# A change to a kernel

A Trainium2 kernel in raw Bass. Each change is traced through the code before it is run; then its result is given, and at the end why.

## The inputs

From the reference program:

~~~python
D_MODEL = 1024
BATCH = 1
SEQ = 2048
DEPTH = 2
A_EXPAND = 2
A_WIDTH = A_EXPAND * D_MODEL
A_GROUPS = 8
A_GROUP_DIM = A_WIDTH // A_GROUPS
CHUNK = 128
HEAD_DIM = 64
Q_HEADS = D_MODEL // HEAD_DIM
KV_HEADS = 2
Q_PER_KV = Q_HEADS // KV_HEADS
WINDOW = 128
ROPE_THETA = 10000.0
EPS = 1e-6
kernel_name = "yoco_gmlp_swa_sink_hybrid"
_drawn_inputs = setup_inputs
def setup_inputs(seed: int = 0) -> dict:
    key = jax.random.key(seed)
    ks = jax.random.split(key, 24)
    na = DEPTH // 2
    nb = DEPTH - na
    D = D_MODEL
    f32 = jnp.float32
    nrm = lambda k, shape, s: jax.random.normal(k, shape, f32) * s
    x = nrm(ks[0], (BATCH, SEQ, D), 1.0)
    c = nrm(ks[1], (BATCH, D), 1.0)
    positions = jnp.broadcast_to(jnp.arange(SEQ, dtype=jnp.int32)[None, :], (BATCH, SEQ))
    return {
        "x": x,
        "c": c,
        "positions": positions,
        "a_norm": 1.0 + nrm(ks[2], (na, D), 0.02),
        "a_ada_w": nrm(ks[3], (na, D, 3 * D), 0.5 * D ** -0.5),
        "a_ada_b": nrm(ks[4], (na, 3 * D), 0.01),
        "a_w_in": nrm(ks[5], (na, D, 3 * A_WIDTH), D ** -0.5),
        "a_ln_g": 1.0 + nrm(ks[6], (na, A_WIDTH), 0.02),
        "a_ln_b": nrm(ks[7], (na, A_WIDTH), 0.02),
        "a_w_s": nrm(ks[8], (na, A_GROUPS, CHUNK, CHUNK), CHUNK ** -0.5),
        "a_b_s": 1.0 + nrm(ks[9], (na, A_GROUPS, CHUNK), 0.02),
        "a_w_out": nrm(ks[10], (na, A_WIDTH, D), A_WIDTH ** -0.5),
        "kv_norm": 1.0 + nrm(ks[11], (D,), 0.02),
        "w_kv": nrm(ks[12], (D, 2 * KV_HEADS * HEAD_DIM), D ** -0.5),
        "b_norm": 1.0 + nrm(ks[13], (nb, D), 0.02),
        "b_ada_w": nrm(ks[14], (nb, D, 3 * D), 0.5 * D ** -0.5),
        "b_ada_b": nrm(ks[15], (nb, 3 * D), 0.01),
        "b_w_in": nrm(ks[16], (nb, D, 2 * Q_HEADS * HEAD_DIM), D ** -0.5),
        "b_sinks": nrm(ks[17], (nb, Q_HEADS), 0.5),
        "b_w_out": nrm(ks[18], (nb, Q_HEADS * HEAD_DIM, D), (Q_HEADS * HEAD_DIM) ** -0.5),
        "final_norm": 1.0 + nrm(ks[19], (D,), 0.02),
    }
def setup_inputs(seed=0):
    import zlib
    import numpy as np
    out = dict(_drawn_inputs(seed))
    spreads = {}
    factors = {'a_norm': 8.0,
     'a_ada_b': 8.0,
     'a_ln_g': 25.585,
     'a_ln_b': 24.779,
     'a_b_s': 8.0,
     'kv_norm': 25.763,
     'b_norm': 25.378,
     'b_ada_b': 8.0,
     'b_sinks': 64.0,
     'final_norm': 7.924}
    for name, (base, spread) in spreads.items():
        noise = np.random.default_rng([zlib.crc32(name.encode()), seed]).standard_normal(out[name].shape)
        drawn = base * np.exp(spread * noise) if base else spread * noise
        out[name] = __import__('jax').numpy.asarray(drawn.astype(out[name].dtype))
    for name, factor in factors.items():
        out[name] = (out[name] * factor).astype(out[name].dtype)
    return out
~~~

## The kernel

This version passes the check below. Parts that the changes do not touch are left out, as marked.

~~~python
import concourse.bass as bass
from concourse import mybir
from contextlib import ExitStack
F32 = mybir.dt.float32
F32R = mybir.dt.float32r
I32 = mybir.dt.int32
U32 = mybir.dt.uint32
ALU = mybir.AluOpType
ACT = mybir.ActivationFunctionType
AXIS_X = mybir.AxisListType.X
P = 128
D = 1024
SEQ = 2048
WIDTH = 2 * D
KT = D // P
T = 512
NG = SEQ // T
NC = T // P
GROUPS = 8
GD = WIDTH // GROUPS
FT = WIDTH // P
HEAD = 64
HEADS = D // HEAD
KVH = 2
# ... lines 25 to 33 left out
PI_BELOW = 3.1415925
# ... lines 35 to 37 left out
STEPS = 16
# ... lines 39 to 50 stand in the diff
    return kv, block, 4 * (2 * kv + st % 2)
def yoco_kernel(nc, x, c, positions, a_norm, a_ada_w, a_ada_b, a_w_in, a_ln_g, a_ln_b, a_w_s, a_b_s,
# ... lines 53 to 55 left out
    with ctx:
        base = (nc.sbuf_base + 63) // 64 * 64
        ctx.enter_context(nc.sbuf_tensor("arena", [P, (nc.sbuf_bytes_remaining - 256) // 4], F32))
        limit = nc.sbuf_top
        here = [base]
        K = 1024
# ... lines 62 to 65 left out
        def place(name, at, shape, dt):
            return nc.alloc_sbuf_tensor_at(name, [P] + shape, dt, offset=at)
        raw_at, whi_at, late_at = region(16 * K), region(16 * K), region(16 * K)
        h0_at, r1_at, r2_at, vy_at, x1_at = (region(16 * K), region(32 * K), region(32 * K),
                                             region(32 * K), region(16 * K))
        vyh_at = vy_at + 16 * K
# ... lines 72 to 87 left out
        gu = place("gu", gt + 4 * K, [2, T], F32)
        wz = place("wz", gt + 8 * K, [2, T], F32)
# ... lines 90 to 99 stand in the diff
        xt = place("xt", vy_at, [KT, T], F32)
        ob = place("ob", vy_at, [KT, T], F32)
        fn = place("fn", late_at, [D], F32)
        bt = place("bt", late_at + 4 * K, [2, 512], F32)
        hfx = place("hfx", late_at + 8 * K, [2, T], F32)
        junk = place("junk", late_at + 12 * K, [D], F32)
        xn = place("xn", vyh_at, [2, D], F32)
        xs = place("xs", r1_at, [NC, D], F32)
        cs = place("cs", vyh_at, [2, T], F32)
# ... lines 109 to 115 stand in the diff
        dst = place("dst", region(4 * K), [NC, KVH, P], F32R)
        vf = place("vf", region(2560), [5, P], F32)
        wst = place("wst", region(4 * K), [GROUPS, P], F32)
        rs = place("rs", region(4 * K), [GROUPS * P], F32)
        bsh = place("bsh", region(4 * K), [GROUPS * P], F32)
        gate_a = place("gate_a", region(4 * K), [D], F32)
        gate_b = place("gate_b", region(4 * K), [D], F32)
        ident = place("ident", region(512), [P], F32)
        ot_at = region(1024)
        ot = place("ot", ot_at, [2, P], F32)
        ones = place("ones", ot_at, [P], F32)
# ... lines 127 to 137 left out
        sinks, nsinks = small("sinks", HEADS), small("nsinks", HEADS)
        sc = small("sc", KT)
        sct = small("sct", KT)
        ga, sa, gb, sb_ = small("ga", KT), small("sa", KT), small("gb", KT), small("sb", KT)
        lngh, lnbh = small("lngh", FT), small("lnbh", FT)
# ... lines 143 to 145 left out
        ssq1, r1, r1t = small("ssq1", NC), small("r1", NC), small("r1t", NC)
# ... lines 147 to 153 left out
        freq, fexp, fbase, sign = small("freq", 1), small("fexp", 1), small("fbase", 1), small("sign", 1)
        assert used[0] <= small_at + SMALL
        assert here[0] <= limit, (here[0], limit)
        ps = ctx.enter_context(nc.psum_tensor("ps", [P, 4096], F32))
        def bank(b, n=512, at=0):
            return ps[:, 512 * b + at:512 * b + at + n]
        tables = nc.dram_tensor("rope_tables", [NG, P, 2, T], F32).ap()
        per = {}
        def sem(name, per_group=0):
            s = ctx.enter_context(nc.semaphore(name))
            per[name] = per_group
            return s
        def at(name, i, k):
            return per[name] * i + k
        raw_in = [sem(f"raw_in{q}", 16 * (UNITS // 2 + GROUPS)) for q in range(4)]
        kv_in = sem("kv_in", 16)
# ... lines 170 to 176 stand in the diff
        xt_full = sem("xt_full", 8)
        mix_full = sem("mix_full", 16)
        t1_full = sem("t1_full", 8)
# ... lines 180 to 183 left out
        x_sq, h_hi = sem("x_sq", 1), sem("h_hi", 8)
        v_gelu, u_gelu, z_tanh, y_hi = sem("v_gelu", 16), sem("u_gelu", 16), sem("z_tanh", 16), sem("y_hi", 16)
        x1_sq, x1_norm, kvn_hi, kv_copied = (sem("x1_sq", 4), sem("x1_norm", 4), sem("kvn_hi", 8),
                                             sem("kv_copied", 4))
        xt_copied = sem("xt_copied", 8)
        v_hi, d_hi, hb_hi, k_hi, k_dup = (sem("v_hi", 1), sem("d_hi", 1), sem("hb_hi", 8), sem("k_hi", 1),
# ... lines 190 to 193 left out
        sin_done = sem("sin_done")
        w_lo, kv_scaled, kv_split = sem("w_lo", 2 * UNITS), sem("kv_scaled", 1), sem("kv_split", 1)
        pool_pro, pool_mask = sem("pool_pro"), sem("pool_mask")
# ... lines 197 to 203 stand in the diff
        x1_ready, kvn_lo = sem("x1_ready", 4), sem("kvn_lo", 8)
        shifted, d_f, vd_lo, hb_f, hb_lo = (sem("shifted", 1), sem("d_f", 1), sem("vd_lo", 1), sem("hb_f", 8),
                                            sem("hb_lo", 8))
        rope_read, roped, k_lo, q_lo = sem("rope_read", 9), sem("roped", 9), sem("k_lo", 1), sem("q_lo", 8)
        m_ready, r_ready, o_done = sem("m_ready", 16), sem("r_ready", 16), sem("o_done", 16)
# ... lines 209 to 215 stand in the diff
            with eng.Fori(1, NG) as i:
# ... lines 217 to 229 left out
        def h_tile(kt, hl):
            return h_low[:, kt, hl, :] if kt < 4 else h_high[:, kt - 4, hl, :]
        @block.sync
        def _(sp):
# ... lines 234 to 265 left out
            def group(i):
                first = isinstance(i, int)
                def v_slab(j):
                    for ku in range(2):
                        if isinstance(j, int) and j == 0:
                            continue
                        unit(i, U_V // 2 + j, ku,
                             lambda kt: [wa[:, 4 * ku + kt:4 * ku + kt + 2, bass.ds(WIDTH + 512 * j, 512)]])
# ... lines 274 to 287 stand in the diff
                    .then_inc(x1_in, 16)
# ... lines 289 to 299 left out
                sp.wait_ge(piece_done, pieces(i, U_UZ + 15, 8))
                sp.dma_start(kv_raw[:], wkv).then_inc(kv_in, 16)
                with sp.Fori(1, 4) as k:
                    a_out_units(k)
                def b_units(s, after_last):
                    for ku in range(2):
                        unit(i, U_Q // 2 + s, ku,
                             lambda kt: [wb[:, 4 * ku + kt:4 * ku + kt + 2, bass.ds(512 * s, 512)]], after_last=after_last)
# ... lines 308 to 314 stand in the diff
                for k in range(2):
# ... lines 316 to 342 left out
        def _(pool):
# ... lines 344 to 376 left out
            def lo(i, half, p, halves=(0, 1)):
                for hh in halves:
                    rows_ = slice(2 * hh, 2 * hh + 2)
                    pool.wait_ge(w_hi, at("w_hi", i, 2 * (2 * half + p) + hh + 1))
                    g.tensor_tensor(wlo[p][:, rows_], raw[p][:, rows_], whi[p][:, rows_].bitcast(F32),
                                    ALU.subtract).then_inc(w_lo, 1)
# ... lines 383 to 393 left out
            def group(i):
# ... lines 395 to 421 left out
                for st in range(STEPS + 2):
                    if st >= 2:
# ... lines 424 to 427 left out
                        g.tensor_tensor(pt[:, k % 2, 2:4].rearrange("p a (h q) -> p (a h) q", h=4),
                                        pt[:, k % 2, 0:2].bitcast(F32).rearrange("p a (h q) -> p (a h) q", h=4),
                                        keep[:, None, :].broadcast_to([P, 8, P]), ALU.mult).then_inc(pt_masked, 1)
                    if st < STEPS:
                        pool.wait_ge(r_ready, at("r_ready", i, st + 1))
# ... lines 433 to 447 stand in the diff
                    lo(i + 1, 0, 1)
# ... lines 449 to 458 left out
        def _(act):
# ... lines 460 to 474 left out
            def hi(i, half, p, extra=0, halves=(0, 1)):
                for hh in halves:
                    rows_ = slice(2 * hh, 2 * hh + 2)
                    arrived = raw_in[2 * p + hh]
                    act.wait_ge(arrived, at(arrived_name(p, hh), i, 16 * (half + 1 + extra)))
                    s.activation(whi[p][:, rows_], raw[p][:, rows_], ACT.Copy).then_inc(w_hi, 1)
# ... lines 481 to 484 left out
            def x_squares(n):
                for cnk in range(NC):
# ... lines 487 to 489 left out
                    last = squares(xs, ssq, cnk)
# ... lines 491 to 503 stand in the diff
                    act.wait_ge(roped, at("roped", i, n - 1))
                for q in range(4):
                    o = 32 * (q ^ 1)
                    last = s.activation(zb[32 * q:32 * q + 32, 2 * (n % 2), :], ps[o:o + 32, 512 * b:512 * b + 512],
                                        ACT.Copy)
                last.then_inc(swapped, 1)
# ... lines 510 to 529 left out
            def group(i):
                first = isinstance(i, int)
                def v_slab(j, extra=0):
                    hi(i, j + 1, 0, extra=extra)
                    for cnk in range(NC):
                        act.wait_ge(piece_done, pieces(i, U_V + 2 * j + 1, 2 * cnk + 2))
                        dst = vy[:, bass.ds(2048 * j, 2048)].rearrange("p (g c n) -> p g c n", g=2, c=NC)
                        s.activation(dst[:, :, cnk, :], bank(4 + cnk).rearrange("p (g n) -> p g n", g=2),
                                     ACT.Gelu_apprx_tanh).then_inc(v_gelu, 1)
                    hi(i, j + 1, 1, extra=extra)
# ... lines 540 to 549 stand in the diff
                    v_slab(3, 1)
                def uz_slab(g, peeled, units=True):
# ... lines 552 to 555 left out
                    for ft in range(2):
                        act.wait_ge(piece_done, pieces(i, U_UZ + 2 * g + 1, 2 * ft + 2))
                        s.activation(gu[:, ft, :], bank(ft), ACT.Gelu_apprx_tanh).then_inc(u_gelu, 1)
                    for ft in range(2):
                        act.wait_ge(piece_done, pieces(i, U_UZ + 2 * g + 1, 2 * ft + 6))
                        s.activation(wz[:, ft, :], bank(2 + ft), ACT.Tanh, scale=0.5).then_inc(z_tanh, 1)
                    if units:
                        hi(i, U_UZ // 2 + 1 + g, 1, extra=g + 2)
                def y_round(ku):
                    if ku == 1:
                        act.wait_ge(piece_done, pieces(i, U_UZ + 15, 8))
                    elif ku >= 2:
                        act.wait_ge(piece_done, pieces(i, U_AO + 2 * ku - 3, 8))
                    for t in range(4):
# ... lines 570 to 575 stand in the diff
                hi(i, 12, 0, extra=8)
# ... lines 577 to 581 left out
                hi(i, 13, 1, extra=8)
# ... lines 583 to 590 stand in the diff
                def x1_squares(cnk):
# ... lines 592 to 603 stand in the diff
                        s.activation(xt[:, 4 * hh:4 * hh + 4, P * cnk:P * cnk + P],
# ... lines 605 to 609 left out
                def copy_kv(cnk):
                    act.wait_ge(kv_full, at("kv_full", i, cnk + 1))
# ... lines 612 to 631 stand in the diff
                    s.activation(hb[:, kt, 0, :], zb[:, kt % 2, :], ACT.Copy).then_inc(hb_hi, 1)
# ... lines 633 to 648 stand in the diff
                s.activation(ks[64:P, 1, 0, P:5 * P], zb[64:P, 1, :], ACT.Copy).then_inc(k_hi, 1)
# ... lines 650 to 655 left out
                    .then_inc(k_dup, 1)
# ... lines 657 to 662 stand in the diff
                for st in range(STEPS + 3):
                    if 2 <= st <= STEPS + 1:
# ... lines 665 to 668 left out
                        s.activation(pt[:, k % 2, 0, :], bank(6), ACT.Copy).then_inc(pt_hi, 1)
# ... lines 670 to 678 left out
                    if st >= 3:
# ... lines 680 to 685 left out
                        s.activation(ot[64:P], low[:, :, 1, :], ACT.Copy).then_inc(o_low, 1)
                    for what, n in Q_AT_STEP.get(st, ()):
                        q_do[what](i, n)
                    for n in Z_AT_STEP.get(st, ()):
# ... lines 690 to 697 stand in the diff
                if first:
                    x_squares(1)
# ... lines 700 to 706 stand in the diff
                    h_round(i + 1)
# ... lines 708 to 722 left out
        def _(dve):
# ... lines 724 to 726 left out
            dve.wait_ge(pe_pro, 1)
            v.tensor_copy(vec[:], bank(0, ROWS)).then_inc(dve_pro, 1)
# ... lines 729 to 731 left out
            dve.wait_ge(act_pro, 1)
# ... lines 733 to 746 stand in the diff
                    dve.drain()
                    dve.wait_ge(ada_in[n % 4], 16 * (n // 4 + 1))
                    if kt == 0:
                        if piece >= 1:
                            dve.wait_ge(ada_mm, piece)
                        v.tensor_scalar(acc[:], adw[:, n % 4, :], sc[:, 0:1], None, ALU.mult) \
                            .then_inc(ada_used, 1)
                    else:
                        v.scalar_tensor_tensor(acc[:], adw[:, n % 4, :], sc[:, kt:kt + 1], acc[:],
                                               ALU.mult, ALU.add).then_inc(ada_used, 1)
# ... lines 757 to 762 left out
            def x_scale(n):
                dve.wait_ge(x_rstd, at("x_rstd", n, 1))
# ... lines 765 to 780 stand in the diff
            ada_sum(0)
            x_scale(0)
# ... lines 783 to 794 stand in the diff
                    dve.drain()
                    v.tensor_scalar(tab[:, 2, :], tab[:, 1, :], MAGIC, None, ALU.add)
                    dve.drain()
                    v.tensor_scalar(tab[:, 1, :], tab[:, 2, :], -MAGIC, None, ALU.add)
                    dve.drain()
                    v.scalar_tensor_tensor(tab[:, 2, :], tab[:, 1, :], -C1, tab[:, 0, :], ALU.mult, ALU.add)
                    dve.drain()
                    v.scalar_tensor_tensor(tab[:, 2, :], tab[:, 1, :], -C2, tab[:, 2, :], ALU.mult, ALU.add)
                    dve.drain()
                    v.scalar_tensor_tensor(tab[:, 2, :], tab[:, 1, :], -C3, tab[:, 2, :], ALU.mult, ALU.add)
# ... lines 805 to 814 stand in the diff
                dve.wait_ge(swapped, at("swapped", i, n + 1))
                v.tensor_tensor(whole, bank(b), cs[:, 0, :], ALU.mult).then_inc(rope_read, 1)
                v.tensor_tensor(other, other, cs[:, 1, :], ALU.mult)
                dve.drain()
                v.tensor_tensor(whole, whole, other, ALU.add).then_inc(roped, 1)
# ... lines 820 to 841 left out
            def group(i):
                first = isinstance(i, int)
# ... lines 844 to 848 left out
                if first:
                    for j in range(4):
# ... lines 851 to 863 stand in the diff
                    dve.wait_ge(piece_done, pieces(i, 0, 0))
                    dve.nop(nofuse=True)
                dve.drain()
                for cnk in range(NC):
                    last = v.bn_aggr(mv[:, cnk, :], stats[:, cnk].rearrange("p j s -> p (j s)"))
                last.then_inc(v_mean, 1)
# ... lines 870 to 902 left out
                def y_rest(ku):
                    dve.drain()
                    for t in range(4 * ku, 4 * ku + 4):
                        dve.wait_ge(y_hi, at("y_hi", i, t + 1))
                        y = y_hl[ku % 2]
                        v.tensor_tensor(y[:, t % 4, 1, :], vy[:, T * t:T * t + T], y[:, t % 4, 0, :].bitcast(F32),
                                        ALU.subtract).then_inc(y_lo, 1)
                uz_group(0, first)
                with dve.Fori(1, GROUPS - 1) as j:
# ... lines 912 to 919 stand in the diff
                    ins = v.tensor_tensor(tmp, bank(4 * n + cnk), gate[:, 512 * n:512 * n + 512], ALU.mult)
# ... lines 921 to 926 left out
                        ins.then_inc(signal, 1)
# ... lines 928 to 933 stand in the diff
                def complete(k):
# ... lines 935 to 940 stand in the diff
                        dve.wait_ge(kvn_hi, at("kvn_hi", i, 2 * cnk + hh + 1))
                        v.tensor_tensor(kvn[:, cnk, 4 * hh:4 * hh + 4, 1, :],
# ... lines 943 to 954 stand in the diff
                dve.nop(nofuse=True)
                def hb_whole(kt):
                    dve.drain()
                    v.tensor_scalar(zb[:, kt % 2, :], xt[:, kt, :], gb[:, kt:kt + 1], sb_[:, kt:kt + 1],
                                    ALU.mult, ALU.add).then_inc(hb_f, 1)
                hb_whole(0)
                for kt in range(KT):
                    if kt + 1 < KT:
                        hb_whole(kt + 1)
# ... lines 964 to 978 stand in the diff
# ... lines 979 to 982 left out
                v.tensor_tensor(ks[64:P, 1, 1, P:5 * P], zb[64:P, 1, :], ks[64:P, 1, 0, P:5 * P].bitcast(F32),
                                ALU.subtract).then_inc(k_lo, 1)
                q_in(i, 1)
                q_out(i, 0)
# ... lines 987 to 992 stand in the diff
# ... lines 993 to 1059 left out
                for cnk in range(NC):
                    dve.wait_ge(x2_rstd, at("x2_rstd", i, cnk + 1))
                    v.scalar_tensor_tensor(x1[:, cnk, :], x1[:, cnk, :], r2[:, cnk:cnk + 1], fn[:],
                                           ALU.mult, ALU.mult).then_inc(final, 1)
            groups(dve, group)
        @block.tensor
        def _(pe):
            t_ = nc.tensor
            def split3(dst, stat, mov, start, stop):
                t_.matmul(dst, stat[0], mov[0], start=start, stop=False)
                t_.matmul(dst, stat[0], mov[1], start=False, stop=False)
                return t_.matmul(dst, stat[1], mov[0], start=False, stop=stop)
# ... lines 1072 to 1086 stand in the diff
                    last = t_.matmul(bank(b, 1, col + m), acc[:, P * m:P * m + P], ones[:, 0:1],
                                     start=True, stop=True)
                last.then_inc(ada_mm, 1)
            def ada_rows(piece):
                pe.wait_ge(ada_used, KT * (piece + 1))
                for n in range(2):
                    last = t_.matmul(bank(n), ones[:], acc[:, 512 * n:512 * n + 512], start=True, stop=True)
                last.then_inc(ada_mm, 1)
            def x_transposes(n, kts):
# ... lines 1096 to 1102 stand in the diff
            ada_columns(0, 7, P)
# ... lines 1104 to 1109 stand in the diff
                first = isinstance(i, int)
                def half_pieces(unit, piece, before=None, parity=None, ks=range(8)):
                    for k in ks:
                        j, hh = in_halves(parity, k)
# ... lines 1114 to 1120 left out
                def v_slab(j):
                    for ku in range(2):
# ... lines 1123 to 1130 left out
                        def piece(cnk, k):
                            kt = 4 * ku + k
                            tok = slice(P * cnk, P * cnk + P)
                            return split3(bank(4 + cnk), (h_tile(kt, 0)[:, tok], h_tile(kt, 1)[:, tok]),
                                          (whi[ku][:, k, :], wlo[ku][:, k, :]), kt == 0, kt == KT - 1)
# ... lines 1136 to 1142 stand in the diff
                        if j < 3:
                            ada_columns(2 + j, 2, KT * (j - 1))
                        else:
                            pe.wait_ge(dve_pro, 3)
                            ada_rows(5)
                    pe.wait_ge(dve_pro, 4)
# ... lines 1149 to 1249 left out
                def filler(f):
                    unit = U_Q + 2 + f // 8
                    ku = unit % 2
                    def bank_read(j):
                        if unit == 34:
                            q_read(j)
                        elif unit == 36:
                            q_read(4 + j)
                        elif unit == 38:
                            pe.wait_ge(zb_used, at("zb_used", i, 1 + j))
                    half_pieces(unit, feature_piece(ku, hb_of), bank_read, ku, (f % 8,))
# ... lines 1261 to 1280 left out
                def values(k):
                    kv, blk, h0 = step_of(k)
                    if k == 0:
                        pe.wait_ge(vd_lo, at("vd_lo", i, 1))
# ... lines 1285 to 1289 left out
                    t_.matmul(bank(7), vst[:, blk, kv, :], p4[:, 1, :], start=False, stop=False)
# ... lines 1291 to 1304 stand in the diff
                            return
                        if n == 0:
                            pe.wait_ge(zb_used, at("zb_used", i, 5 + cnk))
                        elif cnk == 2:
                            pe.wait_ge(pt_lo, at("pt_lo", i, 16))
                        elif cnk == 3:
                            pe.wait_ge(o_done, at("o_done", i, 16))
                    def piece(cnk, kk):
                        f = 4 * k + kk
                        tok = slice(P * cnk, P * cnk + P)
                        return split3(bank(4 * n + cnk), (oz[:, f, 0, tok], oz[:, f, 1, tok]),
# ... lines 1316 to 1330 stand in the diff
                def x_ahead(n, kts, read):
# ... lines 1332 to 1362 left out
~~~

## The check

Each version is built for the chip and then run in the instruction-level simulator with its race detector on. The run must end, and the outputs must be finite and agree with the reference within bounds. A version can fail by a data race, a semaphore race, a deadlock, NaN or inf, wrong values, a read of memory that it has not written, or a refusal by the build. The simulator fills memory that was never written with NaN and refuses most reads of bytes that still belong to an earlier tile.

## Change 1, to the kernel above

~~~diff
--- before.py
+++ after.py
@@ -39,12 +39,13 @@
 ROW_C, ROW_AN, ROW_KVN, ROW_BN, ROW_LNG, ROW_LNB, ROW_AB, ROW_BB = 0, 8, 16, 24, 32, 48, 64, 80
 ROWS = 96
 SMALL = 1536
-HALF_AT_STEP = {3: (36, 0), 4: (36, 1), 6: (37, 0), 7: (37, 1), 8: (38, 0), 9: (38, 1), 11: (39, 0), 12: (39, 1),
-                13: (40, 0), 14: (40, 1), 16: (41, 0), 17: (41, 1)}
-Q_AT_STEP = {3: (("in", 4),), 4: (("in", 5), ("out", 4)), 5: (("in", 6), ("out", 5), ("in", 7)),
+HALF_AT_STEP = {3: [(36, 0)], 4: [(36, 1)], 5: [(37, 0)], 6: [(37, 1)], 7: [(38, 0)], 8: [(38, 1)], 10: [(39, 0)],
+                11: [(39, 1)], 12: [(40, 0)], 14: [(40, 1)], 16: [(41, 0)], 17: [(41, 1), (42, 0), (42, 1)]}
+Q_AT_STEP = {3: (("in", 4),), 4: (("in", 5), ("out", 4), ("in", 6)), 5: (("out", 5), ("in", 7)),
              6: (("out", 6), ("out", 7))}
-Z_AT_STEP = {8: (0,), 9: (1,), 10: (2, 3), 14: (4, 5), 15: (6, 7)}
+Z_AT_STEP = {8: (0,), 9: (1, 2), 10: (3,), 13: (4,), 14: (5,), 15: (6, 7)}
 OZ_AT_STEP = {11: (0,), 12: (1, 2), 13: (3,)}
+FILLERS = [5] + [3] * 13 + [2] * 2
 LAST = [(0, 0), (0, 1), (0, 2), (1, 0), (1, 1), (0, 3), (1, 2), (1, 3)]
 def step_of(st):
     kv, block = st // 8, (st % 8) // 2
@@ -90,10 +91,10 @@
         cc = place("cc", gt + 14 * K, [2, P], F32)
         wsg = place("wsg", gt + 15 * K, [P], F32)
         adw = place("adw", r2_at, [4, D], F32)
-        acc = place("acc", r2_at + 16 * K, [D], F32)
-        tabi = place("tabi", r2_at + 20 * K, [T], I32)
-        tab = place("tab", r2_at + 22 * K, [3, T], F32)
-        tabo = place("tabo", r2_at + 28 * K, [2, T], F32)
+        acc = place("acc", late_at, [D], F32)
+        tabi = place("tabi", r2_at, [NG, T], I32)
+        tabo = place("tabo", late_at, [2, 2, T], F32)
+        tab = place("tab", late_at + 8 * K, [3, T], F32)
         vy = place("vy", vy_at, [GROUPS * 2 * T], F32)
         rows = place("rows", vy_at, [P], F32)
         wsn = place("wsn", vy_at + 4 * K, [GROUPS, P], F32)
@@ -109,7 +110,7 @@
         pp = place("pp", vyh_at + 4 * K, [2, 4, P], F32)
         zb = place("zb", vyh_at + 8 * K, [4, T], F32)
         kf = place("kf", vyh_at + 12 * K, [NC, P], F32)
-        df = place("df", vyh_at + 14 * K, [NC, P], F32)
+        df = place("df", late_at + 8 * K, [NC, P], F32)
         x1 = place("x1", x1_at, [NC, D], F32)
         ks = place("ks", region(10 * K), [KVH, 2, 5 * P], F32R)
         vst = place("vst", region(5 * K), [5, KVH, P], F32R)
@@ -170,7 +171,7 @@
         x_in, x1_in, fn_in, cs_in = (sem("x_in", 16), sem("x1_in", 16), sem("fn_in", 16), sem("cs_in", 16))
         rows_in, ws_in, bs_in, bc_in = sem("rows_in"), sem("ws_in"), sem("bs_in"), sem("bc_in")
         ada_in = [sem(f"ada_in{r}") for r in range(4)]
-        pos_in, tab_out = sem("pos_in"), sem("tab_out")
+        pos_in, tab_out = sem("pos_in"), [sem(f"tab_out{k}") for k in range(2)]
         y_out = sem("y_out", 64)
         piece_done, kv_full = sem("piece_done", PIECES), sem("kv_full", 4)
         pe_pro, ada_mm = sem("pe_pro"), sem("ada_mm")
@@ -197,7 +198,7 @@
         x_rstd, v_rstd, x1_rstd, x2_rstd = sem("x_rstd", 1), sem("v_rstd", 1), sem("x1_rstd", 4), sem("x2_rstd", 4)
         p_norm, pt_masked = sem("p_norm", 16), sem("pt_masked", 16)
         dve_pro, ada_used = sem("dve_pro"), sem("ada_used")
-        x_norm, h_f, h_lo = sem("x_norm", 1), sem("h_f", 8), sem("h_lo", 8)
+        x_norm, h_lo = sem("x_norm", 1), sem("h_lo", 8)
         v_mean = sem("v_mean", 1)
         vs_ready, z_used, mix_used, y_done, y_lo = (sem("vs_ready", 8), sem("z_used", 16), sem("mix_used", 16),
                                                     sem("y_done", 8), sem("y_lo", 16))
@@ -209,7 +210,8 @@
         pt_lo = sem("pt_lo", 16)
         zb_used, oz_f, oz_lo = sem("zb_used", 8), sem("oz_f", 8), sem("oz_lo", 8)
         bo_read, x2_ready, final = sem("bo_read", 8), sem("x2_ready", 4), sem("final", 4)
-        tab_ready, sign_done = sem("tab_ready"), sem("sign_done")
+        tab_ready, sign_done, ga_done, rs_done = (sem("tab_ready"), sem("sign_done"), sem("ga_done"),
+                                                  sem("rs_done"))
         block = ctx.enter_context(nc.Block())
         def groups(eng, body):
             body(0)
@@ -274,14 +276,14 @@
                 if first:
                     for j in range(4):
                         v_slab(j)
-                        if j >= 1:
-                            sp.wait_ge(tab_ready, j)
-                        sp.dma_start(tabi[:], positions[:, T * j:T * j + T].broadcast_to([P, T])) \
-                            .then_inc(pos_in, 16)
                         ada_piece(2 + j)
                 else:
                     with sp.Fori(1, 4) as j:
                         v_slab(j)
+                if first:
+                    sp.wait_ge(ada_used, 6 * KT)
+                    sp.dma_start(tabi[:], positions.rearrange("o (n t) -> o n t", n=NG).broadcast_to([P, NG, T])) \
+                        .then_inc(pos_in, 16)
                 if not first:
                     sp.wait_ge(y_out, at("y_out", i, 0))
                 sp.dma_start(x1[:], x[0, bass.ds(T * i, T), :].rearrange("(c p) d -> p c d", p=P)) \
@@ -308,7 +310,8 @@
                 b_units(0, True)
                 sp.wait_ge(t1_full, at("t1_full", i, 8))
                 if first:
-                    sp.wait_ge(tab_out, 16 * NG)
+                    for k in range(2):
+                        sp.wait_ge(tab_out[k], 16 * NG // 2)
                 sp.dma_start(cs[:], tables[bass.ds(i, 1)].rearrange("o p a t -> (o p) a t")).then_inc(cs_in, 16)
                 with sp.Fori(1, 4) as s:
                     b_units(s, False)
@@ -433,15 +436,13 @@
                         g.tensor_tensor(pp[:, st % 2], pp[:, st % 2],
                                         rden[:, st % 2, :, None].broadcast_to([P, 4, P]), ALU.mult) \
                             .then_inc(p_norm, 1)
-                    if st in HALF_AT_STEP:
-                        n, hh = HALF_AT_STEP[st]
+                    for n, hh in HALF_AT_STEP.get(st, ()):
                         lo(i, n // 2, n % 2, (hh,))
                 if first:
                     x_stage(1)
                 else:
                     with pool.If(i < NG - 1):
                         x_stage(i + 1)
-                lo(i, 21, 0)
                 lo(i, 21, 1)
                 def ahead():
                     lo(i + 1, 0, 0)
@@ -491,13 +492,19 @@
                 last.then_inc(x_sq, 1)
             def h_round(n):
                 for kt in range(KT):
-                    act.wait_ge(h_f, at("h_f", n, kt + 1))
-                    s.activation(h_tile(kt, 0), hfx[:, kt % 2, :], ACT.Copy).then_inc(h_hi, 1)
+                    act.wait_ge(xt_full, at("xt_full", n, kt + 1))
+                    if kt >= 2:
+                        act.wait_ge(h_lo, at("h_lo", n, kt - 1))
+                    for dst_ in (hfx[:, kt % 2, :], h_tile(kt, 0)):
+                        last = s.activation(dst_, bank(kt % 4), ACT.Identity, bias=sa[:, kt:kt + 1],
+                                            scale=ga[:, kt:kt + 1])
+                    last.then_inc(h_hi, 1)
             hi(0, 0, 0)
             hi(0, 0, 1)
             act.wait_ge(dve_pro, 1)
             s.activation(sct[:], vec[:, ROW_C:ROW_C + KT], ACT.Tanh, scale=0.5).then_inc(act_pro, 1)
             x_squares(0)
+            act.wait_ge(ga_done, 1)
             h_round(0)
             def swap_halves(i, n, b):
                 if n >= 2:
@@ -540,10 +547,6 @@
                 if first:
                     for j in range(4):
                         v_slab(j, 1 if j == 3 else 0)
-                        act.wait_ge(tab_ready, j + 1)
-                        s.activation(tabo[:], tabo[:], ACT.Sin).then_inc(sin_done, 1)
-                        act.wait_ge(sign_done, j + 1)
-                        act.dma_start(tables[j], tabo[:]).then_inc(tab_out, 16)
                 else:
                     with act.Fori(0, 3) as j:
                         v_slab(j)
@@ -570,6 +573,13 @@
                         act.wait_ge(y_done, at("y_done", i, 2 * ku + t // 2 + 1))
                         s.activation(y_hl[ku % 2][:, t, 0, :], vy[:, T * (4 * ku + t):T * (4 * ku + t) + T],
                                      ACT.Copy).then_inc(y_hi, 1)
+                def sines(js):
+                    for j in js:
+                        act.wait_ge(tab_ready, j + 1)
+                        s.activation(tabo[:, j % 2], tabo[:, j % 2], ACT.Sin).then_inc(sin_done, 1)
+                    for j in js:
+                        act.wait_ge(sign_done, j + 1)
+                        act.dma_start(tables[j], tabo[:, j % 2]).then_inc(tab_out[j % 2], 16)
                 uz_slab(0, first)
                 with act.Fori(1, 7) as j:
                     uz_slab(j, False)
@@ -583,8 +593,12 @@
                 act.wait_ge(kv_scaled, at("kv_scaled", i, 1))
                 s.activation(kv_hi[:], kv_raw[:], ACT.Copy).then_inc(kv_rounded, 1)
                 y_round(2)
+                if first:
+                    sines((0, 1))
                 hi(i, 14, 0, extra=8)
                 hi(i, 14, 1, extra=8)
+                if first:
+                    sines((2, 3))
                 y_round(3)
                 hi(i, 15, 0, extra=8)
                 hi(i, 15, 1, extra=8)
@@ -592,12 +606,6 @@
                     act.drain()
                     act.wait_ge(x1_ready, at("x1_ready", i, cnk + 1))
                     squares(x1, ssq1, cnk).then_inc(x1_sq, 1)
-                def normalise(cnk):
-                    act.wait_ge(x1_rstd, at("x1_rstd", i, cnk + 1))
-                    if cnk >= 2:
-                        act.wait_ge(t1_full, at("t1_full", i, 2 * (cnk - 1)))
-                    s.activation(xn[:, cnk % 2, :], x1[:, cnk, :], ACT.Copy, scale=r1[:, cnk:cnk + 1]) \
-                        .then_inc(x1_norm, 1)
                 def kvn_round(cnk):
                     for hh in range(2):
                         act.wait_ge(t1_full, at("t1_full", i, 2 * cnk + hh + 1))
@@ -612,20 +620,17 @@
                     s.activation(kf[:, cnk, :], bank(cnk, P), ACT.Copy)
                     s.activation(vf[:, cnk + 1, :], bank(cnk, P, P), ACT.Copy).then_inc(kv_copied, 1)
                 x1_squares(0)
-                normalise(0)
                 x1_squares(1)
-                normalise(1)
                 kvn_round(0)
                 x1_squares(2)
-                normalise(2)
                 kvn_round(1)
                 x1_squares(3)
-                normalise(3)
+                hi(i, 16, 0, extra=8, halves=(0,))
                 kvn_round(2)
+                hi(i, 16, 0, extra=8, halves=(1,))
                 act.wait_ge(shifted, at("shifted", i, 1))
                 copy_kv(0)
                 kvn_round(3)
-                hi(i, 16, 0, extra=8)
                 copy_kv(1)
                 for kt in range(KT):
                     act.wait_ge(hb_f, at("hb_f", i, kt + 1))
@@ -633,16 +638,9 @@
                     if kt in (1, 3):
                         copy_kv(2 if kt == 1 else 3)
                 hi(i, 16, 1, extra=8)
-                act.drain()
-                s.activation(vst[:, 1:5, :, 0:HEAD], vf[:, 1:5, :].rearrange("p b (k d) -> p b k d", k=KVH),
-                             ACT.Copy).then_inc(v_hi, 1)
-                act.wait_ge(d_f, at("d_f", i, 1))
-                s.activation(dst[:, :, :, 0:HEAD], df[:].rearrange("p b (k d) -> p b k d", k=KVH), ACT.Copy) \
-                    .then_inc(d_hi, 1)
                 act.wait_ge(kt_full, at("kt_full", i, 1))
                 act.wait_ge(hb_lo, at("hb_lo", i, 8))
                 swap_halves(i, 0, 4)
-                act.wait_ge(vd_lo, at("vd_lo", i, 1))
                 q_in(i, 0)
                 act.wait_ge(roped, at("roped", i, 1))
                 s.activation(ks[0:64, 0, 0, P:5 * P], zb[0:64, 1, :], ACT.Copy)
@@ -657,6 +655,12 @@
                 q_out(i, 1)
                 q_in(i, 2)
                 q_in(i, 3)
+                act.drain()
+                s.activation(vst[:, 1:5, :, 0:HEAD], vf[:, 1:5, :].rearrange("p b (k d) -> p b k d", k=KVH),
+                             ACT.Copy).then_inc(v_hi, 1)
+                act.wait_ge(d_f, at("d_f", i, 1))
+                s.activation(dst[:, :, :, 0:HEAD], df[:].rearrange("p b (k d) -> p b k d", k=KVH), ACT.Copy) \
+                    .then_inc(d_hi, 1)
                 q_out(i, 2)
                 q_out(i, 3)
                 hi(i, 17, 1, extra=8)
@@ -690,8 +694,7 @@
                         z_act(i, n)
                     for n in OZ_AT_STEP.get(st, ()):
                         oz_round(i, n)
-                    if st in HALF_AT_STEP:
-                        n, hh = HALF_AT_STEP[st]
+                    for n, hh in HALF_AT_STEP.get(st, ()):
                         hi(i, n // 2, n % 2, extra=8, halves=(hh,))
                 for n in range(4, 8):
                     oz_round(i, n)
@@ -700,7 +703,6 @@
                 else:
                     with act.If(i < NG - 1):
                         x_squares(i + 1)
-                hi(i, 21, 0, extra=8)
                 hi(i, 21, 1, extra=8)
                 def ahead():
                     hi(i + 1, 0, 0)
@@ -733,14 +735,6 @@
             v.scalar_tensor_tensor(sct[:], sct[:], 1.0, cols(ROW_C, KT), ALU.add, ALU.mult)
             dve.drain()
             v.tensor_scalar(sc[:], sct[:], 0.5, None, ALU.mult)
-            dve.wait_ge(pe_pro, 2)
-            v.tensor_copy(wst[:].rearrange("p g t -> p (g t)"), ps[:, 512:1536]).then_inc(dve_pro, 1)
-            dve.wait_ge(pe_pro, 3)
-            v.tensor_copy(rs[:], ps[:, 512:1536])
-            dve.wait_ge(bs_in, 16)
-            v.tensor_scalar(bsh[:], bsh[:], 0.5, None, ALU.mult)
-            dve.wait_ge(bc_in, 48)
-            v.tensor_scalar(nsinks[:], sinks[:], -1.0, None, ALU.mult)
             def ada_sum(piece):
                 for kt in range(KT):
                     n = KT * piece + kt
@@ -765,16 +759,8 @@
                 for cnk in range(NC):
                     last = v.tensor_scalar(xs[:, cnk, :], xs[:, cnk, :], x_rs[:, cnk:cnk + 1], None, ALU.mult)
                 last.then_inc(x_norm, 1)
-            def h_stage(n):
-                def whole(kt):
-                    dve.drain()
-                    dve.wait_ge(xt_full, at("xt_full", n, kt + 1))
-                    v.tensor_scalar(hfx[:, kt % 2, :], bank(kt % 4), ga[:, kt:kt + 1], sa[:, kt:kt + 1],
-                                    ALU.mult, ALU.add).then_inc(h_f, 1)
-                whole(0)
-                for kt in range(KT):
-                    if kt + 1 < KT:
-                        whole(kt + 1)
+            def h_stage(n, kts=range(KT)):
+                for kt in kts:
                     dve.wait_ge(h_hi, at("h_hi", n, kt + 1))
                     v.tensor_tensor(h_tile(kt, 1), hfx[:, kt % 2, :], h_tile(kt, 0).bitcast(F32), ALU.subtract) \
                         .then_inc(h_lo, 1)
@@ -783,12 +769,23 @@
             ada_sum(1)
             dve.wait_ge(ada_mm, 2)
             ada_columns(7, P, ROW_AB, ROW_AN, ga[:], sa[:])
+            v.tensor_copy(lngh[:, 0:1], lngh[:, 0:1]).then_inc(ga_done, 1)
             h_stage(0)
+            dve.wait_ge(pe_pro, 2)
+            v.tensor_copy(wst[:].rearrange("p g t -> p (g t)"), ps[:, 512:1536]).then_inc(dve_pro, 1)
+            dve.wait_ge(pe_pro, 3)
+            v.tensor_copy(rs[:], ps[:, 512:1536]).then_inc(rs_done, 1)
+            dve.wait_ge(bs_in, 16)
+            v.tensor_scalar(bsh[:], bsh[:], 0.5, None, ALU.mult)
+            dve.wait_ge(bc_in, 48)
+            v.tensor_scalar(nsinks[:], sinks[:], -1.0, None, ALU.mult)
             def table(j):
-                dve.wait_ge(pos_in, 16 * (j + 1))
-                v.tensor_scalar(tab[:, 0, :], tabi[:], freq[:], None, ALU.mult)
-                if j >= 1:
-                    dve.wait_ge(tab_out, 16 * j)
+                dve.drain()
+                dve.wait_ge(pos_in, 16)
+                v.tensor_scalar(tab[:, 0, :], tabi[:, j, :], freq[:], None, ALU.mult)
+                if j >= 2:
+                    dve.wait_ge(tab_out[j % 2], 16)
+                    dve.nop(nofuse=True)
                 for m, turn in ((0, 0.25), (1, 0.0)):
                     dve.drain()
                     v.tensor_scalar(tab[:, 1, :], tab[:, 0, :], 1.0 / TWO_PI, turn, ALU.mult, ALU.add)
@@ -805,10 +802,13 @@
                     dve.drain()
                     v.tensor_scalar(tab[:, 2, :], tab[:, 2, :], turn * TWO_PI, PI_BELOW, ALU.add, ALU.min)
                     dve.drain()
-                    last = v.tensor_scalar(tabo[:, m, :], tab[:, 2, :], -PI_BELOW, None, ALU.max)
+                    last = v.tensor_scalar(tabo[:, j % 2, m, :], tab[:, 2, :], -PI_BELOW, None, ALU.max)
                 last.then_inc(tab_ready, 1)
-                dve.wait_ge(sin_done, j + 1)
-                v.tensor_scalar(tabo[:, 1, :], tabo[:, 1, :], sign[:], None, ALU.mult).then_inc(sign_done, 1)
+            def signs(js):
+                for j in js:
+                    dve.wait_ge(sin_done, j + 1)
+                    v.tensor_scalar(tabo[:, j % 2, 1, :], tabo[:, j % 2, 1, :], sign[:], None, ALU.mult) \
+                        .then_inc(sign_done, 1)
             def rope(i, n, b):
                 whole, other = zb[:, 2 * (n % 2) + 1, :], zb[:, 2 * (n % 2), :]
                 dve.drain()
@@ -851,13 +851,11 @@
                         ada_sum(2 + j)
                         if j == 1:
                             v.tensor_tensor(gate_a[:], gate_a[:], ps[:, 0:1024], ALU.add).then_inc(dve_pro, 1)
-                        table(j)
                         v_stats(j)
                     dve.wait_ge(ada_mm, 5)
                     ada_columns(2, 0, ROW_BB, ROW_BN, gb[:], sb_[:])
                     dve.wait_ge(ada_mm, 6)
                     v.tensor_tensor(gate_b[:], gate_b[:], ps[:, 0:1024], ALU.add).then_inc(dve_pro, 1)
-                    dve.wait_ge(tab_out, 16 * NG)
                 else:
                     with dve.Fori(0, 4) as j:
                         v_stats(j)
@@ -912,8 +910,17 @@
                     uz_group(j, False)
                 y_rest(0)
                 uz_group(GROUPS - 1, False)
-                for ku in range(1, 4):
-                    y_rest(ku)
+                y_rest(1)
+                if first:
+                    table(0)
+                    table(1)
+                y_rest(2)
+                if first:
+                    signs((0, 1))
+                    table(2)
+                    table(3)
+                    signs((2, 3))
+                y_rest(3)
                 def residual(n, cnk, ready, gate, tmp, done, signal):
                     dve.drain()
                     dve.wait_ge(piece_done, ready)
@@ -928,6 +935,8 @@
                 dve.wait_ge(x1_in, at("x1_in", i, 16))
                 if first:
                     dve.wait_ge(pool_pro, 1)
+                    for k in range(2):
+                        dve.wait_ge(tab_out[k], 16 * NG // 2)
                 v.tensor_copy(ks[:, :, :, 0:P], ks[:, :, :, 4 * P:5 * P].bitcast(F32))
                 v.tensor_copy(vst[:, 0], vst[:, 4].bitcast(F32))
                 v.tensor_copy(vf[:, 0, :], vf[:, 4, :]).then_inc(shifted, 1)
@@ -935,6 +944,12 @@
                     n, cnk = LAST[k]
                     residual(n, cnk, pieces(i, U_AO + 6, 2 * k + 2), gate_a, bt[:, k % 2, :], None,
                              x1_ready if n == 1 else None)
+                def normalise(cnk):
+                    dve.wait_ge(x1_rstd, at("x1_rstd", i, cnk + 1))
+                    if cnk >= 2:
+                        dve.wait_ge(t1_full, at("t1_full", i, 2 * (cnk - 1)))
+                    v.tensor_scalar(xn[:, cnk % 2, :], x1[:, cnk, :], r1[:, cnk:cnk + 1], None, ALU.mult) \
+                        .then_inc(x1_norm, 1)
                 def kvn_rest(cnk):
                     for hh in range(2):
                         dve.wait_ge(xt_copied, at("xt_copied", i, 2 * cnk + hh + 1))
@@ -943,12 +958,17 @@
                                         xt[:, 4 * hh:4 * hh + 4, P * cnk:P * cnk + P],
                                         kvn[:, cnk, 4 * hh:4 * hh + 4, 0, :].bitcast(F32), ALU.subtract) \
                             .then_inc(kvn_lo, 1)
-                for k in range(6):
+                for k in range(5):
                     complete(k)
+                normalise(0)
+                complete(5)
+                normalise(1)
                 kvn_rest(0)
                 complete(6)
+                normalise(2)
+                kvn_rest(1)
                 complete(7)
-                kvn_rest(1)
+                normalise(3)
                 kvn_rest(2)
                 kvn_rest(3)
                 dve.wait_ge(xt_copied, at("xt_copied", i, 8))
@@ -964,15 +984,6 @@
                     dve.wait_ge(hb_hi, at("hb_hi", i, kt + 1))
                     v.tensor_tensor(hb[:, kt, 1, :], zb[:, kt % 2, :], hb[:, kt, 0, :].bitcast(F32), ALU.subtract) \
                         .then_inc(hb_lo, 1)
-                dve.wait_ge(kv_copied, at("kv_copied", i, 4))
-                v.tensor_tensor(df[:], vf[:, 1:5, :], vf[:, 0:4, :], ALU.subtract).then_inc(d_f, 1)
-                dve.wait_ge(v_hi, at("v_hi", i, 1))
-                v.tensor_tensor(vst[:, 1:5, :, HEAD:P], vf[:, 1:5, :].rearrange("p b (k d) -> p b k d", k=KVH),
-                                vst[:, 1:5, :, 0:HEAD].bitcast(F32), ALU.subtract)
-                dve.drain()
-                dve.wait_ge(d_hi, at("d_hi", i, 1))
-                v.tensor_tensor(dst[:, :, :, HEAD:P], df[:].rearrange("p b (k d) -> p b k d", k=KVH),
-                                dst[:, :, :, 0:HEAD].bitcast(F32), ALU.subtract).then_inc(vd_lo, 1)
                 dve.wait_ge(cs_in, at("cs_in", i, 16))
                 dve.nop(nofuse=True)
                 rope(i, 0, 4)
@@ -987,6 +998,15 @@
                 q_out(i, 1)
                 q_in(i, 2)
                 q_in(i, 3)
+                dve.wait_ge(kv_copied, at("kv_copied", i, 4))
+                v.tensor_tensor(df[:], vf[:, 1:5, :], vf[:, 0:4, :], ALU.subtract).then_inc(d_f, 1)
+                dve.wait_ge(v_hi, at("v_hi", i, 1))
+                v.tensor_tensor(vst[:, 1:5, :, HEAD:P], vf[:, 1:5, :].rearrange("p b (k d) -> p b k d", k=KVH),
+                                vst[:, 1:5, :, 0:HEAD].bitcast(F32), ALU.subtract)
+                dve.drain()
+                dve.wait_ge(d_hi, at("d_hi", i, 1))
+                v.tensor_tensor(dst[:, :, :, HEAD:P], df[:].rearrange("p b (k d) -> p b k d", k=KVH),
+                                dst[:, :, :, 0:HEAD].bitcast(F32), ALU.subtract).then_inc(vd_lo, 1)
                 q_out(i, 2)
                 q_out(i, 3)
                 for st in range(STEPS + 3):
@@ -1072,15 +1092,6 @@
             pe.wait_ge(pool_pro, 1)
             pe.wait_ge(rows_in, 16 * 8)
             t_.transpose(bank(0, ROWS), rows[0:ROWS, :], ident[0:ROWS, 0:ROWS]).then_inc(pe_pro, 1)
-            pe.wait_ge(pool_mask, 1)
-            for g in range(GROUPS):
-                last = t_.transpose(ps[:, 512 + P * g:512 + P * g + P], wsn[:, g, :], ident[:])
-            last.then_inc(pe_pro, 1)
-            pe.wait_ge(dve_pro, 2)
-            for n in range(2):
-                last = t_.matmul(bank(1 + n), ones[:], wst[:, 4 * n:4 * n + 4, :].rearrange("p g t -> p (g t)"),
-                                 start=True, stop=True)
-            last.then_inc(pe_pro, 1)
             def ada_columns(piece, b, col):
                 pe.wait_ge(ada_used, KT * (piece + 1))
                 for m in range(KT):
@@ -1096,7 +1107,7 @@
                 pe.wait_ge(x_norm, at("x_norm", n, 1))
                 for kt in kts:
                     if kt >= 4:
-                        pe.wait_ge(h_f, at("h_f", n, kt - 3))
+                        pe.wait_ge(h_hi, at("h_hi", n, kt - 3))
                     for cnk in range(NC):
                         last = t_.transpose(bank(kt % 4, P, P * cnk), xs[:, cnk, P * kt:P * kt + P], ident[:])
                     last.then_inc(xt_full, 1)
@@ -1104,6 +1115,17 @@
             x_transposes(0, range(4))
             ada_columns(1, 7, P + KT)
             x_transposes(0, range(4, 8))
+            pe.wait_ge(h_hi, 8)
+            pe.wait_ge(pool_mask, 1)
+            for g in range(GROUPS):
+                last = t_.transpose(ps[:, 512 + P * g:512 + P * g + P], wsn[:, g, :], ident[:])
+            last.then_inc(pe_pro, 1)
+            pe.wait_ge(dve_pro, 2)
+            for n in range(2):
+                last = t_.matmul(bank(1 + n), ones[:], wst[:, 4 * n:4 * n + 4, :].rearrange("p g t -> p (g t)"),
+                                 start=True, stop=True)
+            last.then_inc(pe_pro, 1)
+            pe.wait_ge(rs_done, 1)
             def weights(i, unit, hh):
                 pe.wait_ge(w_lo, at("w_lo", i, 2 * unit + hh + 1))
             def group(i):
@@ -1136,7 +1158,6 @@
                         half_pieces(U_V + 2 * j + ku, piece, bank_read, ku)
                 v_slab(0)
                 if first:
-                    pe.wait_ge(h_f, at("h_f", i, 8))
                     ada_rows(2)
                     for j in range(1, 4):
                         v_slab(j)
@@ -1291,14 +1312,16 @@
                     t_.matmul(bank(7), dst[:, blk, kv, :], p4[:, 2, :], start=False, stop=False)
                     t_.matmul(bank(7), dst[:, blk, kv, :], p4[:, 3, :], start=False, stop=True).then_inc(pv_full, 1)
                 for st in range(STEPS):
+                    f = sum(FILLERS[:st])
                     logits(st)
-                    filler(3 * st)
+                    filler(f)
                     if st >= 3:
                         values(st - 3)
-                    filler(3 * st + 1)
+                    filler(f + 1)
                     if st >= 1:
                         p_transposes(st - 1)
-                    filler(3 * st + 2)
+                    for k in range(2, FILLERS[st]):
+                        filler(f + k)
                 def b_out(k, n, ks_):
                     def bank_read(cnk):
                         if k > 0:
@@ -1316,15 +1339,16 @@
                                       (whi[n][:, kk, :], wlo[n][:, kk, :]), f == 0, f == KT - 1)
                     half_pieces(U_BO + 2 * k + n, piece, bank_read, n, ks_)
                 pe.wait_ge(oz_lo, at("oz_lo", i, 4))
-                b_out(0, 0, range(4))
                 values(STEPS - 3)
+                b_out(0, 0, range(2))
                 p_transposes(STEPS - 1)
-                b_out(0, 0, range(4, 8))
+                b_out(0, 0, range(2, 6))
                 values(STEPS - 2)
+                b_out(0, 0, range(6, 8))
                 pe.wait_ge(p_exp, at("p_exp", i, STEPS))
-                b_out(0, 1, range(4))
+                b_out(0, 1, range(2))
                 values(STEPS - 1)
-                b_out(0, 1, range(4, 8))
+                b_out(0, 1, range(2, 8))
                 pe.wait_ge(oz_lo, at("oz_lo", i, 8))
                 b_out(1, 0, range(8))
                 b_out(1, 1, range(2))
~~~

### Trace

1. Hunks in order.
 - `HALF_AT_STEP` becomes lists and gains (42,0),(42,1) at 17. `Q_AT_STEP` and `Z_AT_STEP` shift; `FILLERS` is new.
 - `acc`, `tabo` and `tab` move to `late_at`, `tabi` becomes [NG, T] at `r2_at`, and `df` moves to `late_at + 8K`.
 - `tab_out` is a pair, `h_f` is gone, `ga_done` and `rs_done` are new.
 - Sync issues one positions load after `ada_used` 48.
 - Pool and Act drop the separate (42) halves after the steps.
 - Act takes over the affine of `h_round`; sines move beside `y_round(2)` and `y_round(3)`; `normalise` goes to DVE; `hi(16,0)` is split; the `v_hi`/`d_hi` work moves after `q_in(3)`.
 - DVE moves the tables, signs and df work, and reorders `complete`.
 - PE moves the wsn transposes, uses `FILLERS`, and splits `b_out` differently.

2. Prologue h path. Act waits `ga_done` 1, then `xt_full` kt+1, writes `hfx[:, kt % 2]` and `h_tile(kt,0)` from bank kt%4, and increments `h_hi` on the second. PE reuses bank 0 at kt=4 after `h_hi` 1, so both reads are over. Can Act overwrite hfx before DVE subtracts? At kt=2 it waits `h_lo` 1, at kt=7 `h_lo` 6, the matching slot each time. The bias and scale are [128,1] pointers, legal on ScalarE. `ga_done` rides on a self-copy of `lngh[:, 0:1]`; its first write is in lines left out.

3. Moved transposes. PE waits `h_hi` 8, then writes banks 1 and 2 from wsn; DVE copies to wst (`dve_pro` 2), PE writes banks 1 and 2 again, DVE copies rs, and PE waits `rs_done`. Does `ada_rows(2)` on banks 0 and 1 lose the removed `h_f` 8 wait? `h_hi` 8 covers bank 0 and `rs_done` covers bank 1. `dve_pro` still counts vec, wst, gate_a, gate_b. Act's first write to vy follows PE pieces queued after wsn's transposes.

4. Late region. `acc` takes 0 to 4K, `tabo` 0 to 8K, `tab` 8K to 14K, `hfx` and `junk` lie in 8K to 16K, `bt` in 4K to 8K. PE's last read of acc is `ada_rows(5)`; DVE waits `ada_mm` 6 before the tables. Last hfx read is DVE's own. The next junk write, `x1_squares(0)`, needs `x1_ready`, issued by DVE after all table work. `bt` is first written after both `tab_out[k]` reach 32. The fn load and the placement of gt are in lines left out.

5. Table handshake.
 - DVE runs table 0 and 1 after `y_rest(1)`; `y_rest(2)` needs Act's `y_round(2)`, which precedes `sines((0, 1))`.
 - Act waits `tab_ready` 1 and 2, makes `sin_done` 1 and 2, then waits `sign_done` 1, 2 and issues both stores.
 - DVE signs 0 and 1, then table(2) waits `tab_out[0]` 16 and table(3) `tab_out[1]` 16. The second store on each semaphore is issued only after those waits, so 16 cannot be met by a mixture of two DMAs, the hazard the Trainium skill's DMA page describes.
 - `sines((2, 3))` waits `tab_ready` 3, 4, then `sign_done` 3, 4, then `y_round(3)` feeds `y_rest(3)`. No cycle.
 - Sync waits both at 32 before reading the DRAM tables.

6. tabi. 8 KiB at `r2_at` lies over adw; the load waits `ada_used` 48, which is 6 pieces of 8, so every adw read is complete. It must survive the uz phase until table(3). Does something write r2 meanwhile? `y_hl` and the normalised v are placed in lines left out. `y_round(1)` waits for unit 23, so `y_hl[1]` lies over h. kvn is written while `y_hl` is still read, so it is apart from them; an arrangement with y in r1 and kvn in r2 fits. No printed line shows a conflict.

7. df and the removed `vd_lo` wait. `zb` spans vyh+8K to 16K, formerly over kf and df. `q_in(0)` uses zb[2] and zb[3]; kf at 12K is read by PE before `kt_full`, already waited for. df is elsewhere now, so the wait has nothing left to guard. The new d_f exchange: both engines finish `q_in(3)` first, then `d_f`, `v_hi`, `d_hi`, `vd_lo`; PE's `values(0)` waits `vd_lo`. The next hfx write comes much later on Act, behind values that needed `vd_lo`.

8. DVE normalise. `normalise(2)` waits `t1_full` 2 before `complete(7)`; the old code already had `kvn_rest(0)` ahead of `complete(6)`, needing those transposes. `kvn_rest(1)` now stands before `complete(7)` and needs `t1_full` 4. If chunk 1's transposes used bank 7, freed only by `complete(7)`, this would lock. The PE lines are left out; kept as a risk. xn lies over vyh, whose Act reads DVE has passed through `y_hi` 16.

9. Fillers. 5 + 39 + 4 = 48, six units 34 to 39. PE's f starts at 0, 5, 8, 11, 14, 17, …, 41, 44, 46. Taking an odd unit's halves in turn, two pieces a bank:
 - q4 at step 3 needs f=9, in PE step 2. q5 and q6 at step 4 need f=11 and 13, q7 at step 5 needs f=15.
 - z0 at 8 needs f=25; z1, z2 at 9 need 27, 29; z3 at 10 needs 31. All lie in PE's same step.
 - z4 at Act step 13 needs f=41, PE step 13's first filler. PE gets there on exp 12 and pt 10, both from Act step 12. z5 needs 43 behind `p_transposes(12)`: pt 11 comes in Act step 13. z6, z7 need 46, 47, behind `values(12)`.
 - (37,0) at 5 needs unit 35's f=15, PE step 4; (38,1) at 8 needs f=23, step 7; (40,1) at 14 needs f=39, step 12.

10. Tail. (42,1) at step 17 needs unit 40 finished, that is `b_out(0, 0, range(6, 8))`, which follows `values(14)`: pt 14 and o 13 come from Act step 16. `b_out(0, 1, range(2))` needs (41,0), made at 16, and (41,1), made at 17, before `values(15)`. Pool's loop reaches 17, so its lists are all run. `lo(i, 21, 1)` follows in the same order as Act's.

11. In6 after out4 in step 4. Act's `swap_halves` waits `roped` for the older user of that zb slot, and DVE's rope follows its own out4; the slot is free.

12. Nothing printed fails. The riskiest new access is the double-buffered tabo under DMA and bt, closed by `dve.wait_ge(tab_out[k], 16 * NG // 2)`. The residual risks are tabi's survival in r2 and the order of `kvn_rest(1)` before `complete(7)`. The forecast is a pass.

Verdict before the run: it passes the check (chance of passing: 70 in 100).

### Result

The version passed the check.

## Why change 1 passed

A near version failed with a semaphore race:

~~~text
SemaphoreRace: DVE (I-3893) waits for semaphore $118 tab_out >= 16, which can be met by Activation (I-1850) (incremented it to 16) and also by Activation (I-1852) (incremented it to 32): on hardware the wait may pass after either.
~~~

From that version to this one:

~~~diff
--- before.py
+++ after.py
@@ -172,5 +172,5 @@
         rows_in, ws_in, bs_in, bc_in = sem("rows_in"), sem("ws_in"), sem("bs_in"), sem("bc_in")
         ada_in = [sem(f"ada_in{r}") for r in range(4)]
-        pos_in, tab_out = sem("pos_in"), sem("tab_out")
+        pos_in, tab_out = sem("pos_in"), [sem(f"tab_out{k}") for k in range(2)]
         y_out = sem("y_out", 64)
         piece_done, kv_full = sem("piece_done", PIECES), sem("kv_full", 4)
@@ -311,5 +311,6 @@
                 sp.wait_ge(t1_full, at("t1_full", i, 8))
                 if first:
-                    sp.wait_ge(tab_out, 16 * NG)
+                    for k in range(2):
+                        sp.wait_ge(tab_out[k], 16 * NG // 2)
                 sp.dma_start(cs[:], tables[bass.ds(i, 1)].rearrange("o p a t -> (o p) a t")).then_inc(cs_in, 16)
                 with sp.Fori(1, 4) as s:
@@ -579,5 +580,5 @@
                     for j in js:
                         act.wait_ge(sign_done, j + 1)
-                        act.dma_start(tables[j], tabo[:, j % 2]).then_inc(tab_out, 16)
+                        act.dma_start(tables[j], tabo[:, j % 2]).then_inc(tab_out[j % 2], 16)
                 uz_slab(0, first)
                 with act.Fori(1, 7) as j:
@@ -784,5 +785,5 @@
                 v.tensor_scalar(tab[:, 0, :], tabi[:, j, :], freq[:], None, ALU.mult)
                 if j >= 2:
-                    dve.wait_ge(tab_out, 16 * (j - 1))
+                    dve.wait_ge(tab_out[j % 2], 16)
                     dve.nop(nofuse=True)
                 for m, turn in ((0, 0.25), (1, 0.0)):
@@ -935,4 +936,6 @@
                 if first:
                     dve.wait_ge(pool_pro, 1)
+                    for k in range(2):
+                        dve.wait_ge(tab_out[k], 16 * NG // 2)
                 v.tensor_copy(ks[:, :, :, 0:P], ks[:, :, :, 4 * P:5 * P].bitcast(F32))
                 v.tensor_copy(vst[:, 0], vst[:, 4].bitcast(F32))
~~~

The easiest place to break is reuse of the two `tabo` slots while Activation stores them to `tables`. `sines((0, 1))` issues two stores with only a `sign_done` wait between, none on `tab_out`, and DVE refills slot 0 in `table(2)` and slot 1 in `table(3)`.

The near version put every store on one `tab_out` and waited `16 * (j - 1)`. The message says `>= 16` could be met by either of two Activation increments, to 16 and to 32. By the Trainium skill's DMA page, each store posts its 16 piecemeal from engines that finish independently. Two stores in flight can therefore fill 16 together, and slot 0 could be overwritten while still being read.

Here store j increments `tab_out[j % 2]` and `table(j)`, for j of 2 and 3, waits for 16 there. The second store on each semaphore waits for `sign_done` 3 or 4, which DVE signals only after that wait. One store per semaphore is thus in flight.

The later total is 16 * 4 // 2 = 32 on each. Sync takes it before reading `tables`. DVE takes it before writing `bt`, which covers slot 1 at `late_at + 4 * K`; dropping that wait alone is not run.

The rule comes from the message and the DMA page.

On a chip. No chip run of this version is shown, and a pass in the simulator leaves that open.

The trace in hindsight. The forecast was right. Step 5 decided it: it ran the handshake and named the mixture of two DMAs, the near version's fault. Step 4 closed `bt` over `tabo`.

Two statements of step 9 are false. "All lie in PE's same step": z3 stands at step 10, but f=31 belongs to PE step 9, which runs 29 to 31, and z0's f=25 and z1's f=27 belong to PE steps 7 and 8. "z6, z7 need 46, 47, behind `values(12)`": z6 needs 45, and fillers 45 and 46 are issued before `values(12)`; only 47 follows it. These fillers come earlier than stated, so none adds a risk.

Step 6 guessed the layout of r1 and r2, and step 9 the order of halves; steps 8 and 11 rested on left-out lines. The pass settles, for the simulator, `tabi`'s survival and `kvn_rest(1)` before `complete(7)`.

To carry over. When a DMA staging buffer is split in two and both stores are issued back to back, check that no wait below their total counts both on one semaphore. Check also that each semaphore's next store is ordered after the wait on its previous one, or after that previous store's own increment.
